# A change to a kernel

A Trainium2 kernel in Tile for eight cores. Each change is traced through the code before it is run; then its result is given, and at the end why.

## The inputs

From the reference program:

~~~python
D_MODEL = 1024
BATCH = 1
SEQ = 1024
DEPTH = 2
N_EVEN = (DEPTH + 1) // 2
N_ODD = DEPTH // 2
HEAD_DIM = 64
EPS = 1e-6
A_WIDTH = D_MODEL // 2
A_EXPAND = 128
A_HEADS = A_WIDTH // A_EXPAND
A_HEAD_V = A_WIDTH // A_HEADS
A_CHUNK = 32
B_WIDTH = D_MODEL - A_WIDTH
B_HEADS = B_WIDTH // HEAD_DIM
DILATED_PATTERNS = ((128, 1), (512, 4), (2048, 16))
B_QBLOCK = 128
EVEN_IN = 4 * A_WIDTH + 3 * B_WIDTH
C_HEADS = D_MODEL // HEAD_DIM
C_KV_HEADS = 4
C_GROUP = C_HEADS // C_KV_HEADS
C_KV_WIDTH = C_KV_HEADS * HEAD_DIM
CMP_LEN = 32
CMP_STRIDE = 16
CMP_HIDDEN = 2 * HEAD_DIM
SLC_BLOCK = 64
SLC_TOPN = 8
SLC_QBLOCK = 32
WIN = 512
WIN_QBLOCK = 128
ODD_IN = D_MODEL + 6 * C_KV_WIDTH + 3 * C_HEADS
D_FF = -(-8 * D_MODEL // (3 * 256)) * 256
kernel_name = 'hybrid_hgrn2_dilated_nsa_trunk'
_drawn_inputs = setup_float32
def setup_float32(seed: int = 0) -> dict:
    key = jax.random.key(0)
    ks = jax.random.split(key, 20)
    def nrm(k, shape, scale):
        return jax.random.normal(k, shape, jnp.float32) * scale
    def gain(k, shape):
        return 1.0 + 0.02 * jax.random.normal(k, shape, jnp.float32)
    return {
        'x': nrm(ks[0], (BATCH, SEQ, D_MODEL), 1.0),
        'attn_norm': gain(ks[1], (DEPTH, D_MODEL)),
        'ffn_norm': gain(ks[2], (DEPTH, D_MODEL)),
        'hy_w_in': nrm(ks[3], (N_EVEN, D_MODEL, EVEN_IN), D_MODEL ** -0.5),
        'hy_lb_logits': nrm(ks[4], (N_EVEN, A_WIDTH), 0.1),
        'hy_o_gain': gain(ks[5], (N_EVEN, A_WIDTH)),
        'hy_q_gain': gain(ks[6], (N_EVEN, HEAD_DIM)),
        'hy_k_gain': gain(ks[7], (N_EVEN, HEAD_DIM)),
        'hy_w_out': nrm(ks[8], (N_EVEN, D_MODEL, D_MODEL), D_MODEL ** -0.5),
        'nsa_w_in': nrm(ks[9], (N_ODD, D_MODEL, ODD_IN), D_MODEL ** -0.5),
        'nsa_q_gain': gain(ks[10], (N_ODD, HEAD_DIM)),
        'nsa_k_gain': gain(ks[11], (N_ODD, 3, HEAD_DIM)),
        'nsa_cmp_pe': nrm(ks[12], (N_ODD, 2, CMP_LEN, HEAD_DIM), 0.1),
        'nsa_cmp_w1': nrm(ks[13], (N_ODD, 2, CMP_LEN * HEAD_DIM, CMP_HIDDEN), (CMP_LEN * HEAD_DIM) ** -0.5),
        'nsa_cmp_w2': nrm(ks[14], (N_ODD, 2, CMP_HIDDEN, HEAD_DIM), CMP_HIDDEN ** -0.5),
        'nsa_w_out': nrm(ks[15], (N_ODD, D_MODEL, D_MODEL), D_MODEL ** -0.5),
        'ffn_w_gate': nrm(ks[16], (DEPTH, D_MODEL, D_FF), D_MODEL ** -0.5),
        'ffn_w_up': nrm(ks[17], (DEPTH, D_MODEL, D_FF), D_MODEL ** -0.5),
        'ffn_w_down': nrm(ks[18], (DEPTH, D_FF, D_MODEL), D_FF ** -0.5),
    }
def setup_float32(seed=0):
    import zlib
    import numpy as np
    out = dict(_drawn_inputs(seed))
    spreads = {}
    factors = {'attn_norm': 3.107,
     'ffn_norm': 2.864,
     'hy_o_gain': 5.926,
     'hy_q_gain': 8.0,
     'hy_k_gain': 8.0,
     'nsa_q_gain': 8.0,
     'nsa_k_gain': 8.0}
    for name, (base, spread) in spreads.items():
        noise = np.random.default_rng([zlib.crc32(name.encode()), seed]).standard_normal(out[name].shape)
        drawn = base * np.exp(spread * noise) if base else spread * noise
        out[name] = __import__('jax').numpy.asarray(drawn.astype(out[name].dtype))
    for name, factor in factors.items():
        out[name] = (out[name] * factor).astype(out[name].dtype)
    return out
def setup_inputs():
    return {k: jnp.asarray(v).astype(jnp.bfloat16) for k, v in setup_float32(0).items()}
~~~

## The kernel

This version passes the check below. Parts that the changes do not touch are left out, as marked.

~~~python
import numpy as np
import concourse.bass as bass
from concourse import mybir
from contextlib import ExitStack
F32, F16, BF = mybir.dt.float32, mybir.dt.float16, mybir.dt.bfloat16
U16 = mybir.dt.uint16
AF = mybir.ActivationFunctionType
OP = mybir.AluOpType
AX = mybir.AxisListType
NEG = -60000.0
EPS = 1e-6
# ... lines 12 to 18 stand in the diff
    return np.where(c > 0, np.log(np.maximum(c, 1)), NEG)
def _tables():
    t = {}
    p = np.arange(128)
    t["ident"] = np.eye(128, dtype=np.float16)
    d = np.arange(7, -1, -1)
    mrow = np.concatenate([_logm(k * 128 + p[:, None] - p[None, :]) for k in d], 1)
    t["mrow"] = mrow.astype(np.float16)
# ... lines 27 to 66 left out
    z16 = np.zeros((8, 128, 1152), np.float16)
    z32 = np.zeros((8, 128, 392), np.float32)
    for c in range(8):
# ... lines 70 to 77 left out
        for R in range(8):
# ... lines 79 to 89 left out
        for h2 in range(2):
            sel = np.zeros((128, 128), np.float16)
# ... lines 92 to 103 left out
def kernel(tc, ins, outs):
    nc = tc.nc
    V, A, T, GP, SP = nc.vector, nc.scalar, nc.tensor, nc.gpsimd, nc.sync
    tab = {k: nc.inline_tensor(v, name="tab_" + k) for k, v in _tables().items()}
    pid = SP.partition_id()
    SYNC = mybir.DependencyInfo(mybir.DependencyClass.Sync, mybir.DependencyReason.DATA)
    def dbg(name, ap):
        if DBG is not None and name in DBG:
            d = nc.dram_tensor("dbg_" + name, list(ap.shape), ap.dtype, kind="ExternalOutput")
            SP.dma_start(out=d[:], in_=ap)
    def bc(ap, shape):
        return ap.to_broadcast(list(shape))
    gate_on = [None]
    def paced(inst):
        if gate_on[0] is not None:
            tc.add_manual_dep(inst.ins, gate_on[0].ins.name, SYNC, reason="pace")
        return inst
    es = ExitStack()
    with es:
        cp = es.enter_context(tc.sbuf_pool(name="const", bufs=1))
        wp = es.enter_context(tc.sbuf_pool(name="w", bufs=11))
        sp = es.enter_context(tc.sbuf_pool(name="st", bufs=1))
        ps_pools = {}
        def psum(name, na, nb):
            st = ExitStack()
            if na:
                ps_pools["A"] = st.enter_context(tc.psum_pool(name=name + "A", bufs=na, reuse_waits="tile"))
            ps_pools["B"] = st.enter_context(tc.psum_pool(name=name + "B", bufs=nb, reuse_waits="tile"))
            return st
        def PA(shape, dt=F32):
# ... lines 134 to 139 stand in the diff
            h = max(1, shape[0] // split)
            for k in range(0, shape[0], h):
                paced(SP.dma_start(out=w[:, k:k + h, 0:n], in_=src[:, k:k + h, :]))
            return w
        def wview(name, l):
            return ins[name][l].rearrange("(k p) n -> p k n", p=128)
        NLE = "natural_log_exp_and_others"
        A.preload_act_table_set(NLE)
        ident = cp.tile([128, 128], F16, name="ident")
        identb = cp.tile([128, 128], BF, name="identb")
        xb = sp.tile([128, 1024], BF, name="xb")
# ... lines 151 to 155 left out
        SP.dma_start(out=xb[:], in_=ins["x"][0])
        SP.dma_start(out=ident[:], in_=tab["ident"][:])
        gr0 = sp.tile([16, 128], BF, name="gr0")
        gr = sp.tile([128, 128], BF, name="gr")
        GP.memset(gr[:], 0.0)
        A.dma_start(out=gr0[:], in_=ins["attn_norm"].rearrange("l (k p) -> (l k) p", p=128))
        GP.dma_start(out=gr[16:32, :], in_=ins["ffn_norm"].rearrange("l (k p) -> (l k) p", p=128))
        GP.dma_start(out=gr[32:36, :], in_=ins["hy_o_gain"][0].rearrange("(k p) -> k p", p=128))
        GP.dma_start(out=gr[36:37, 0:64], in_=ins["hy_q_gain"][:])
        GP.dma_start(out=gr[37:38, 0:64], in_=ins["hy_k_gain"][:])
        GP.dma_start(out=gr[38:39, 0:64], in_=ins["nsa_q_gain"][:])
        GP.dma_start(out=gr[39:42, 0:64], in_=ins["nsa_k_gain"][0])
# ... lines 168 to 171 left out
        ps0 = psum("p0", 2, 4)
        def filler(n):
            ps = PB([128, 512])
            for _ in range(n):
                T.matmul(ps[:], lhsT=zf[:, 0:128], rhs=zf[:], start=True, stop=True)
        filler(9)
        gc = cp.tile([128, 48], F32, name="gc")
# ... lines 179 to 189 left out
        def rstd_of(out, ss, scale):
            A.activation(out, ss, AF.Ln, bias=epst[0:ss.shape[0]], scale=scale)
            return A.activation(out, out, AF.Exp, scale=-0.5)
        def norm_T(x_ap, xh, gcol, fill=0):
            ss = sp.tile([128, 2], F32, name="ss", tag="nss", bufs=2)
            rs = sp.tile([128, 1], F32, name="rs", tag="nrs", bufs=2)
            for n in range(2):
                xs = x_ap[:, n * 512:(n + 1) * 512]
                junk = sp.tile([128, 512], F16, name="junk", tag="nj")
                if n == 0 and x_ap.dtype == BF:
                    V.scalar_tensor_tensor(xh_[:, 0:512], xs, 1.0 / 1024, xs, OP.mult, OP.mult, accum_out=ss[:, 0:1])
                else:
                    A.activation(junk[:], xs, AF.Square, scale=1.0 / 32, accum_out=ss[:, n:n + 1])
                if n == 0:
                    V.tensor_scalar(ss[:, 0:1], ss[:, 0:1], EPS, None, OP.add)
            A.activation(rs[:], ss[:, 1:2], AF.Ln, bias=ss[:, 0:1])
            A.activation(rs[:], rs[:], AF.Exp, scale=-0.5)
            dg = sp.tile([128, 128], F16, name="dg", tag="ndg")
            V.tensor_scalar(dg[:], ident[:], rs[:], None, OP.mult)
            if fill:
                filler(fill)
            hT = sp.tile([128, 8, 128], F16, name="hT", tag="hT")
            for half in range(2):
                ps = PB([128, 4, 128])
                for k in range(4):
                    kk = half * 4 + k
                    T.matmul(ps[:, k, :], lhsT=xh[:, kk * 128:(kk + 1) * 128], rhs=dg[:], start=True, stop=True)
                if half == 0:
                    V.tensor_tensor(hT[:, 0:4], ps[:], bc(gc[:, gcol:gcol + 4].unsqueeze(2), [128, 4, 128]), OP.mult)
                else:
                    for k in range(3):
# ... lines 221 to 229 stand in the diff
            sq = pool.tile([128, nh * 64], F32, name="sq", tag="sq" + tag, bufs=1)
            A.activation(sq[:], ps, AF.Square, scale=0.125)
            ss = pool.tile([128, nh], F32, name="hss", tag="hss" + tag, bufs=2)
            V.tensor_reduce(ss[:], sq[:].rearrange("p (h c) -> p h c", c=64), AX.X, OP.add)
            rstd_of(ss[:], ss[:], 1.0)
            o = pool.tile([128, nh, 64], F16, name="hn", tag="hn" + tag, bufs=2)
            V.tensor_tensor(o[:], ps.rearrange("p (h c) -> p h c", c=64),
                            bc(ss[:].unsqueeze(2), [128, nh, 64]), OP.mult)
            return o
        x1 = sp.tile([128, 1024], F32, name="x1")
        x2 = sp.tile([128, 1024], F32, name="x2")
        xh = sp.tile([128, 1024], F16, name="xh")
        xh_ = xh
        def resid(xout, ps_half, xin, n):
            s = slice(n * 512, (n + 1) * 512)
            V.tensor_tensor(xout[:, s], ps_half, xin[:, s], OP.add)
            GP.tensor_copy(xh[:, s], xout[:, s])
        def outproj_resid(order, mT_of, wch, xin, xout):
            for n in range(2):
                ps = PB([128, 512])
                for i, k in enumerate(order):
                    T.matmul(ps[:], lhsT=mT_of(k), rhs=wch[n][:, k, :], start=(i == 0), stop=(i == 7))
                resid(xout, ps[:], xin, n)
        def ffn_gu(pool, l, xin, down, sp_=lambda c: 4):
            hT, last = norm_T(xin[:], xh, 16 + 8 * l, fill=4)
            with tc.issue_after(last.ins):
# ... lines 256 to 258 left out
            for c in range(6):
# ... lines 260 to 271 left out
                V.tensor_tensor(act[:, c * 4:c * 4 + nf, :], sg[:, 0:nf, :], up_[:, 0:nf, :], OP.mult)
# ... lines 273 to 276 left out
        def exchange(groups, pace=False):
            pairs = [(o, s) for o, s, _ in groups]
            with tc.collective(replica_groups=G8, shared_outs=[o for o, _ in pairs], sems=len(pairs)) as cc:
                incs = []
                for i, (o, s, kind) in enumerate(groups):
                    if kind == "a2a":
                        incs.append(cc.remote_dma_broadcast_einops(o, s, remote_sem=cc.sems[i], rearrange="R p S f -> S p R f"))
                    else:
                        incs.append(cc.remote_dma_broadcast_einops(o, s, remote_sem=cc.sems[i], repeat="R p f -> S p R f"))
                if pace:
                    gate_on[0] = cc.last_trigger
                for i, (o, s) in enumerate(pairs):
                    cc.wait_inc(cc.sems[i], incs[i], acquire=[o])
        z16 = sp.tile([128, 1152], F16, name="z16")
        z32 = sp.tile([128, 392], F32, name="z32")
        ov = sp.tile([128, 16], BF, name="ov")
        ovf = sp.tile([128, 16], F32, name="ovf")
        QS = sp.tile([128, 8, 256], F16, name="QS")
        QW = sp.tile([128, 8, 256], F16, name="QW")
        KS = sp.tile([128, 8, 128], F16, name="KS")
        KW = sp.tile([128, 8, 128], F16, name="KW")
        KC = sp.tile([128, 64], F16, name="KC")
        slp = sp.tile([64, 4, 128], F16, name="slp")
        vS = sp.tile([128, 8, 66], F16, name="vS")
# ... lines 301 to 307 stand in the diff
            GP.memset(t[:], 0.0)
        with tc.sbuf_pool(name="l0", bufs=1, reuse_waits="tile") as lp:
            hT, _ = norm_T(xb[:], xb, 0)
            mrow = lp.tile([128, 1024], F16, name="mrow")
            Vd = lp.tile([128, 8, 66], F16, name="Vd")
            GP.memset(Vd[:, :, 64:66], 1.0)
            levels = lp.tile([128, 8, 128], U16, name="levels")
# ... lines 315 to 318 left out
            SP.dma_start(out=QK[64:66].rearrange("p a b c -> p (a b c)"),
                         in_=tab["aug0"][bass.ds(pid, 1)].rearrange("o p f -> (o p) f"))
            SP.dma_start(out=mrow[:], in_=tab["mrow"][:])
            e0s = lp.tile([64, 8, 2, 128], F16, name="e0s")
            e0v = lp.tile([128, 8, 64], F16, name="e0v")
            def qk_tr(i, qn):
                for half in range(2):
                    tps = PB([64, 4, 128], F16)
                    for h in range(4):
                        T.transpose(tps[:, h, :], qn[:, half * 4 + h, :], ident[:])
                    o = e0s[:, half * 4:half * 4 + 4, i, :]
                    if half == 0:
                        V.tensor_scalar(o, tps[:], gc[0:64, 36 + i:37 + i], None, OP.mult)
                    else:
                        A.activation(o, tps[:], AF.Copy, scale=gc[0:64, 36 + i:37 + i])
# ... lines 334 to 380 left out
            def g_kh():
                tps = PB([128, 4, 128], F16)
# ... lines 383 to 459 left out
            def d_a(i):
                nb = i + 1
                ps = PA([128, 8, 128]) if i >= 4 else PB([128, 4, 128])
                for c0 in range(0, nb, 4):
                    c1 = min(nb, c0 + 4)
# ... lines 465 to 473 left out
            def d_c(i):
                nb = i + 1
                ps2 = PA([128, 8, 128])
                for c0 in range(0, nb, 4):
                    c1 = min(nb, c0 + 4)
# ... lines 479 to 540 left out
            with tc.collective(replica_groups=G8, shared_outs=[Ur[:], QK[0:64], Vd[:, :, 0:64]], sems=3) as cc:
                inc = [cc.remote_dma_broadcast_einops(QK[0:64].rearrange("p r a f -> p r (a f)"),
                                                      e0s[:].rearrange("p s a f -> p s (a f)"), remote_sem=cc.sems[1],
                                                      rearrange="R p S f -> S p R f"),
                       cc.remote_dma_broadcast_einops(Vd[:, :, 0:64], e0v[:], remote_sem=cc.sems[2],
# ... lines 546 to 549 left out
                inc.append(cc.remote_dma_broadcast_einops(Ur[:], Us[:], remote_sem=cc.sems[0], repeat="R p f -> S p R f"))
                gate_on[0] = cc.last_trigger
                for i_, o in ((1, QK[0:64]), (2, Vd[:, :, 0:64]), (0, Ur[:])):
                    cc.wait_inc(cc.sems[i_], inc[(i_ + 2) % 3], acquire=[o])
# ... lines 554 to 560 left out
            extra = {0: [lambda: g_lv(7)], 1: [lambda: g_lv(6), g_w], 2: [lambda: g_lv(5)], 3: [lambda: g_lm(7), lambda: g_lv(4)],
# ... lines 562 to 603 left out
        SP.dma_start(out=z16[:], in_=tab["z16"][bass.ds(pid, 1)].rearrange("o p f -> (o p) f"))
        SP.dma_start(out=z32[:], in_=tab["z32"][bass.ds(pid, 1)].rearrange("o p f -> (o p) f"))
        SP.dma_start(out=ovf[:], in_=tab["ov"][:])
        GP.tensor_copy(ov[:], ovf[:])
        for q in (QS, QW):
            SP.dma_start(out=q[65:67].rearrange("p a b -> p (a b)"),
                         in_=tab["qaug"][bass.ds(pid, 1)].rearrange("o p f -> (o p) f"))
        SP.dma_start(out=KS[64:128].rearrange("p a b -> p (a b)"), in_=tab["kaug_s"][:])
        SP.dma_start(out=KW[64:67].rearrange("p a b -> p (a b)"), in_=tab["kaug_w"][:])
        SP.dma_start(out=KC[64:67, :], in_=tab["kaug_c"][:])
        for i in range(2):
            SP.dma_start(out=w2[:, i], in_=ins["nsa_cmp_w2"][0, i])
        SP.dma_start(out=peb[:], in_=ins["nsa_cmp_pe"][0].rearrange("i l c -> (i l) c"))
        ps0.close()
        ps0 = psum("p0b", 0, 8)
        with tc.sbuf_pool(name="f0", bufs=1, reuse_waits="tile") as fp:
            yps = [PB([128, 512]) for _ in range(2)]
            wd0 = ins["ffn_w_down"][0].rearrange("(f p) n -> p f n", p=128)
            def down0(act, c, nf):
                tds = [wchunk(wd0[:, c * 4:c * 4 + 4, :], shape=(4, 1024))]
                if nf > 4:
                    tds.append(wchunk(wd0[:, 20:22, :], shape=(2, 1024)))
# ... lines 626 to 629 left out
                    T.matmul(yps[n2][:], lhsT=act[:, c * 4 + f, :], rhs=tds[f // 4][:, f % 4, n2 * 512:(n2 + 1) * 512],
                             start=(c == 0 and f == 0), stop=(c == 4 and f == 5))
            _, last = ffn_gu(fp, 0, x1, down0, lambda c: 8 if c in (1, 2) else 4)
            with tc.issue_after(last.ins):
                A.preload_act_table_set(NLE)
            for n in range(2):
                resid(x2, yps[n][:], x1, n)
        dbg("x2", x2[:])
        with tc.sbuf_pool(name="l1", bufs=1, reuse_waits="tile") as lp:
            CK = lp.tile([64, 8, 128], F16, name="CK")
            CV = lp.tile([64, 8, 128], F16, name="CV")
            Gx = lp.tile([128, 8, 16], F16, name="Gx")
# ... lines 642 to 660 stand in the diff
            e1g = lp.tile([128, 8, 16], F16, name="e1g")
            GP.memset(e1g[:], 0.0)
            def t4(src):
                tps = [PB([64, 4, 128], F16) for _ in range(2)]
                for t in tps:
                    for h in range(4):
# ... lines 667 to 677 stand in the diff
                    for h in range(4):
                        T.transpose(tps[:, h, :], qn[:, g * 4 + h, :], ident[:])
                    for hh in range(2):
                        o = e1q[:, (c * 2 + g) * 2:(c * 2 + g) * 2 + 2, hh * 2:hh * 2 + 2, :].rearrange("p z b t -> p b z t")
                        i_ = tps[:, hh:4:2, :].rearrange("p b (z t) -> p b z t", z=2)
                        if g == 0:
                            V.tensor_scalar(o, i_, gc[0:64, 38:39], None, OP.mult)
                        else:
                            A.activation(o, i_, AF.Copy, scale=gc[0:64, 38:39])
            def v_evac(kind, ps):
# ... lines 688 to 753 stand in the diff
            he = lp.tile([128, 2, 64], F32, name="he")
            st = {}
            def k_h(i):
                if i == 0:
                    st["h"] = PB([128, 2, 64])
# ... lines 759 to 767 stand in the diff
                    A.activation(e_, e_, AF.Exp, scale=-1.0)
                    V.tensor_scalar(e_, e_, 1.0, None, OP.add)
                    V.reciprocal(e_, e_)
                    GP.tensor_tensor(hid[:, :, 0:63], e_, h_, OP.mult)
            def k_k():
                kps = PB([64, 64])
                T.matmul(kps[:], lhsT=hid[:, 0], rhs=w2[:, 0, :], start=True, stop=True)
                ksq = lp.tile([64, 64], F32, name="ksq")
                kss = lp.tile([64, 1], F32, name="kss")
                A.activation(ksq[:], kps[:], AF.Square, scale=0.125, accum_out=kss[:])
                rstd_of(kss[:], kss[:], 1.0)
                A.activation(kcn[:], kps[:], AF.Copy, scale=kss[:])
            def k_t():
                ktp = PB([64, 64], F16)
                T.transpose(ktp[:], kcn[:], ident[0:64, 0:64])
                A.activation(KC[0:64, :], ktp[:], AF.Copy, scale=gc[0:64, 39:40])
            def k_v():
                vps = PB([128, 128])
                T.matmul(vps[0:64, 0:64], lhsT=hid[:, 1], rhs=w2[:, 1, :], start=True, stop=True)
# ... lines 787 to 798 stand in the diff
                for h2 in range(2):
                    T.matmul(gtp[:], lhsT=z16[:, 896 + h2 * 128:1024 + h2 * 128], rhs=Gx[:, :, h2 * 6:6 + h2 * 6],
                             start=(h2 == 0), stop=(h2 == 1))
                V.tensor_copy(gt[:].rearrange("p r c a -> p r (c a)"), gtp[:])
            ow = lp.tile([128, 8, 128], F32, name="ow")
            owr = lp.tile([128, 8, 2, 66], F32, name="owr")
# ... lines 805 to 844 stand in the diff
                    T.transpose(mt[:, hh, :], it.nm[:, hh, :], ident[:])
                A.copy(it.Q[64:65, it.R, :], mt[64:65].rearrange("p a b -> p (a b)"))
            def s_c(it):
                js = it.js
                PT = lp.tile([128, 8, 256], F16, name="PT", tag="PT1", bufs=3)
                for c0 in range(0, len(js), 4):
                    c1 = min(len(js), c0 + 4)
                    ps = PA([128, 4, 256])
                    for b0 in range(c0, c1, 2):
                        b1 = min(c1, b0 + 2)
                        mm = []
                        for b in range(b0, b1):
                            mm.append((b, it.K[0:it.kr, js[b], :], it.Q[0:it.kr, it.R, :], False))
                        if it.tail and b0 == 0:
                            mm.append((0, ident[:], bc(wmaskT.unsqueeze(1), [128, 4, 64]), True))
                        if b1 == len(js):
                            mm.append((b1 - 1, ident[:], bc(cmaskT.unsqueeze(1), [128, 4, 64]), True))
                        for q, (b, l_, r_, is3) in enumerate(mm):
                            o = ps[:, b - c0, :]
                            if is3:
                                o = o.rearrange("p (h t) -> p h t", h=4)
                            T.matmul(o, lhsT=l_, rhs=r_, start=(q == 0), stop=(q == len(mm) - 1))
                    A.activation(PT[:, c0:c1, :], ps[:, 0:c1 - c0, :], AF.Exp)
                it.PT = PT
            def s_d(it):
                js, R = it.js, it.R
                ops = PB([128, 2, 66])
                for hh in range(2):
                    for q, j in enumerate(js):
# ... lines 874 to 903 left out
            def c_scores(b):
# ... lines 905 to 907 left out
                for r in range(4):
                    R = b * 4 + r
# ... lines 910 to 923 left out
            def c_tr(b):
                ptp = PB([128, 4, 128], BF)
                for r in range(4):
                    R = b * 4 + r
                    T.transpose(ptp[:, r, :], pc[:, 2 * R:2 * R + 2, :].rearrange("p a n -> p (a n)"), identb[:])
                A.copy(PcT[:, b * 4:b * 4 + 4], ptp[:])
            def c_top():
                ips = PB([64, 4, 16])
                for r in range(4):
                    for h2 in range(2):
                        T.matmul(ips[:, r, :], lhsT=PcT[:, 4 + r, h2 * 64:(h2 + 1) * 64], rhs=ov[:], start=(h2 == 0), stop=(h2 == 1))
                imp = lp.tile([64, 4, 16], F32, name="imp")
                z3 = z32[0:64, 8:392].rearrange("p (k r m) -> p k r m", k=3, r=8)[:, :, 4:8]
                V.scalar_tensor_tensor(imp[:], ips[:], 1e-37, z3[:, 0], OP.max, OP.mult)
                V.tensor_tensor(imp[:], imp[:], z3[:, 1], OP.add)
# ... lines 939 to 943 left out
                V.tensor_scalar(rep[:], rep[:], 1e38, NEG, OP.is_lt, OP.mult)
                V.tensor_tensor(slp[:, :, 96:112], rep[:], z3[:, 2], OP.min)
            def c_stp():
                stp = PB([128, 4, 64], F16)
                for r in range(4):
                    T.transpose(stp[:, r, :], slp[:, r, :], ident[0:64, 0:64])
                qs4 = QS[:].rearrange("p r (h t) -> p r h t", h=4)
                for r in (3, 2, 1, 0):
                    A.copy(qs4[96:112, 4 + r], bc(stp[96:112, r].unsqueeze(1), [16, 4, 64]))
            def c_out(b):
                cps = PB([128, 4, 128])
                for r in range(4):
                    T.matmul(cps[:, r, :], lhsT=PcT[:, b * 4 + r, :], rhs=VC[:], start=True, stop=True)
                s4 = slice(b * 4, b * 4 + 4)
                A.copy(oc[:, s4], cps[:])
                GP.tensor_tensor(oc[:, s4].rearrange("p r (a c) -> p r a c", a=2), oc[:, s4].rearrange("p r (a c) -> p r a c", a=2),
                                 bc(gt[:, s4, 0, :].unsqueeze(3), [128, 4, 2, 64]), OP.mult)
            def c_add(b):
# ... lines 962 to 972 stand in the diff
            n_ = len(items)
            for s_ in range(n_ + 4):
# ... lines 975 to 981 stand in the diff
                        f()
                if 2 <= s_ <= n_ + 1:
                    s_b(items[s_ - 2])
                if 3 <= s_ <= n_ + 2:
                    s_c(items[s_ - 3])
                if s_ >= 4:
                    s_d(items[s_ - 4])
            dbg("cmb", cmb[:].rearrange("p a b -> p (a b)"))
            x2s = lp.tile([128, 8, 128], F16, name="x2s")
            for half in range(2):
                tps = PB([128, 4, 128], F16)
                rs = slice(4 - half * 4, 8 - half * 4)
                for r in range(4):
                    T.transpose(tps[:, r, :], cmb[:, rs.start + r, :], ident[:])
                if half:
                    V.tensor_copy(x2s[:, rs], tps[:])
                else:
                    A.copy(x2s[:, rs], tps[:])
            x2b = [lp.tile([128, 8, 64], F16, name="x2b%d" % b) for b in range(2)]
            exchange([(x2b[b][:], x2s[:, :, b * 64:b * 64 + 64], "a2a") for b in range(2)])
            wo = wview("nsa_w_out", 0)
            wch = [wchunk(wo[:, :, 0:512]), wchunk(wo[:, :, 512:1024])]
            x2v = [x2b[b][:].rearrange("p (g z) t -> p g (z t)", g=4) for b in range(2)]
            filler(14)
            outproj_resid([0, 2, 4, 6, 1, 3, 5, 7], lambda k: x2v[k % 2][:, k // 2], wch, x2, x1)
        ps1.close()
        dbg("x3", x1[:])
        ps2_ = psum("p2", 0, 8)
        with tc.sbuf_pool(name="f1", bufs=1, reuse_waits="tile") as fp:
            cols = [(0, 256), (256, 512), (512, 768), (768, 896), (896, 1024)]
            fin = [fp.tile([128, b_ - a_], BF, name="fin%d" % q) for q, (a_, b_) in enumerate(cols)]
            ev = [fp.tile([128, 8, 256], BF, name="ev%d" % q) for q in range(4)]
            evs = [e[:] for e in ev[:3]] + [ev[3][:, :, 0:128], ev[3][:, :, 128:256]]
            act, _ = ffn_gu(fp, 1, x1, lambda *a: None)
            wd1 = ins["ffn_w_down"][1].rearrange("(f p) n -> p f n", p=128)
            tds = []
            for c in range(6):
                nf = 4 if c < 5 else 2
                tds.append(wchunk(wd1[:, c * 4:c * 4 + nf, :], shape=(nf, 1024)))
            with tc.collective(replica_groups=G8, shared_outs=evs, sems=5) as cc:
                for q, (a_, b_) in enumerate(cols):
                    s = slice(a_, b_)
                    yps = PB([128, b_ - a_])
                    for f in range(22):
                        T.matmul(yps[:], lhsT=act[:, f, :], rhs=tds[f // 4][:, f % 4, s], start=(f == 0), stop=(f == 21))
                    V.tensor_tensor(fin[q][:], yps[:], x1[:, s], OP.add)
                    inc = cc.remote_dma_broadcast_einops(evs[q], fin[q][:], remote_sem=cc.sems[q], repeat="R p f -> S p R f")
                    cc.wait_inc(cc.sems[q], inc, acquire=[evs[q]])
            for q in range(4):
                a_, b_ = q * 256, q * 256 + 256
                SP.dma_start(out=outs[0][0][:, a_:b_].rearrange("(r p) f -> p r f", p=128), in_=ev[q][:])
        ps2_.close()
~~~

## The check

Each version is built for the chip and then run in the instruction-level simulator with its race detector on. The run must end, and the outputs must be finite and agree with the reference within bounds. A version can fail by a data race, a semaphore race, a deadlock, NaN or inf, wrong values, a read of memory that it has not written, or a refusal by the build. The simulator fills memory that was never written with NaN and refuses most reads of bytes that still belong to an earlier tile. Tile gives a tile its slot at its first write; tiles of one tag take their slots in the order in which the code first writes them, while other ready work may be reordered; a deadlock over slots is found when the kernel is built.

## Change 1, to the kernel above

~~~diff
--- before.py
+++ after.py
@@ -12,7 +12,9 @@
 G8 = [list(range(8))]
 DBG = None
 def input_shard_spec():
-    return {"x": (None, ("core_a", "core_b", "hbm"), None)}
+    ax = ("core_a", "core_b", "hbm")
+    return {"x": (None, ax, None), "nsa_cmp_w1": (None, None, ax, None),
+            "nsa_cmp_pe": (None, None, ax, None)}
 def _logm(d):
     c = ((d >= 0) & (d <= 128)).astype(np.int64)
     c = c + ((d >= 0) & (d <= 512) & (d % 4 == 0)) + ((d >= 0) & (d % 16 == 0))
@@ -134,6 +136,9 @@
             return ps_pools["A"].tile(shape, dt, name="A", tag="A")
         def PB(shape, dt=F32):
             return ps_pools["B"].tile(shape, dt, name="B", tag="B")
+        def PX(shape):
+            return PA(shape) if px[0] else PB(shape)
+        px = [False]
         def wchunk(src, shape=(8, 512), n=None, split=4):
             w = wp.tile([128, shape[0], shape[1]], BF, name="w", tag="w")
             n = n or shape[1]
@@ -221,9 +226,9 @@
                         last = A.activation(hT[:, 4 + k], ps[:, k], AF.Copy, scale=gc[:, gcol + 4 + k:gcol + 5 + k])
                     V.tensor_scalar(hT[:, 7], ps[:, 3], gc[:, gcol + 7:gcol + 8], None, OP.mult)
             return hT, last
-        def proj_tok(hT, w, n=512):
-            ps = PB([128, 512])
-            for k in range(8):
+        def proj_tok(hT, w, n=512, ps=None, ks=range(8)):
+            ps = ps or PX([128, 512])
+            for k in ks:
                 T.matmul(ps[:, 0:n], lhsT=hT[:, k, :], rhs=w[:, k, 0:n], start=(k == 0), stop=(k == 7))
             return ps
         def headnorm(pool, ps, nh, tag):
@@ -301,7 +306,7 @@
         vW = sp.tile([128, 8, 66], F16, name="vW")
         nmt = [sp.tile([128, 2, 128], F16, name="nm%d" % i) for i in range(6)]
         w2 = sp.tile([128, 2, 64], BF, name="w2")
-        peb = sp.tile([64, 64], BF, name="peb")
+        peb = sp.tile([8, 64], BF, name="peb")
         QK = sp.tile([128, 8, 2, 128], F16, name="QK")
         GP.memset(QK[64:128], 0.0)
         for t in nmt:
@@ -642,19 +647,20 @@
             w1i = wview("nsa_w_in", 0)
             def w1c(c0, n=512):
                 return wchunk(w1i[:, :, c0:c0 + n], n=n)
-            wq0, wq1, wkw, wks, wkc, wgg = w1c(0), w1c(512), w1c(2048), w1c(1536), w1c(1024), w1c(2560, 48)
-            w1 = []
-            def load_w1(i):
-                w = wp.tile([64, 32, 128], BF, name="w", tag="w")
-                for q in range(2):
-                    paced(SP.dma_start(out=w[:, q * 16:q * 16 + 16],
-                                       in_=ins["nsa_cmp_w1"][0, i, q * 1024:q * 1024 + 1024].rearrange("(l c) m -> c l m", c=64)))
-                w1.append(w)
-            load_w1(0)
-            load_w1(1)
+            w1m = QK[0:64].rearrange("p a b c -> p (a b c)").bitcast(BF)[:, 0:1024]
+            for i in range(2):
+                SP.dma_start(out=w1m[:, i * 512:i * 512 + 512].rearrange("c (l m) -> c l m", l=4),
+                             in_=ins["nsa_cmp_w1"][0, i].rearrange("(l c) m -> c l m", c=64))
+            wq0, wq1, wkw, wkc, wks, wgg = w1c(0), w1c(512), w1c(2048), w1c(1024), w1c(1536), w1c(2560, 48)
+            w1a = [wp.tile([64, 8, 512], BF, name="w", tag="w") for _ in range(2)]
+            def w1(i, l):
+                return w1a[i][:, l // 4, l % 4 * 128:l % 4 * 128 + 128]
             cmask, cmaskT = z16[:, 0:128], z16[:, 128:192]
             wmask, wmaskT = z16[:, 192:320], z16[:, 320:384]
-            hT, _ = norm_T(x2[:], xh, 8, fill=9)
+            filler(9)
+            ps0.close()
+            ps1 = psum("p1", 3, 2)
+            hT, _ = norm_T(x2[:], xh, 8)
             e1q = lp.tile([64, 8, 4, 64], F16, name="e1q")
             e1k = lp.tile([64, 8, 4, 128], F16, name="e1k")
             e1v = lp.tile([128, 2, 8, 64], F16, name="e1v")
@@ -667,11 +673,12 @@
                         T.transpose(t[:, h, :], src[:, h, :], ident[:])
                 return tps
             def kev(tps, kind, scale):
-                A.activation(e1k[:, 0:8:2, kind, :], tps[0][:], AF.Copy, scale=1.0 if scale is None else scale)
+                r_ = A.activation(e1k[:, 0:8:2, kind, :], tps[0][:], AF.Copy, scale=1.0 if scale is None else scale)
                 if scale is None:
-                    V.tensor_copy(e1k[:, 1:8:2, kind, :], tps[1][:])
+                    v_ = V.tensor_copy(e1k[:, 1:8:2, kind, :], tps[1][:])
                 else:
-                    V.tensor_scalar(e1k[:, 1:8:2, kind, :], tps[1][:], scale, None, OP.mult)
+                    v_ = V.tensor_scalar(e1k[:, 1:8:2, kind, :], tps[1][:], scale, None, OP.mult)
+                return r_, v_
             def q_evac(c, qn):
                 for g in range(2):
                     tps = PB([64, 4, 128], F16)
@@ -688,66 +695,123 @@
                 src = ps[:, 256:512].rearrange("p (g c) -> p g c", g=4)
                 V.tensor_copy(e1v[:, kind, 0:8:2], src)
                 A.copy(e1v[:, kind, 1:8:2], src)
+            class Item:
+                pass
+            def item(sel, R, n):
+                it = Item()
+                it.sel, it.R, it.nm = sel, R, nmt[n % 6]
+                it.Q, it.K, it.vt = (QS, KS, vS) if sel else (QW, KW, vW)
+                it.kr = 128
+                it.tail = not sel and R >= 4
+                it.js = list(range(R - 4 if it.tail else 0, R + 1))
+                return it
+            def s_a(it, hhs=(0, 1), after=None):
+                js, n = it.js, len(it.js)
+                per = 4 if n <= 4 else 8
+                ps = None
+                for hh in hhs:
+                    if n > 4 or hh == 0:
+                        ps = PA([128, 2 if n <= 4 else 1, per, 128])
+                    h0 = hh if n <= 4 else 0
+                    lq = it.Q[0:it.kr, it.R, hh * 128:(hh + 1) * 128]
+                    for c0 in range(0, n, 4):
+                        c1 = min(n, c0 + 4)
+                        adds = []
+                        if it.tail and c0 == 0:
+                            adds.append((0, wmask))
+                        if c1 == n:
+                            adds.append((c1 - 1, cmask))
+                        T.matmul(ps[:, h0, c0:c1, :], lhsT=lq, rhs=it.K[0:it.kr, js[c0]:js[c1 - 1] + 1, :], start=True, stop=not adds)
+                        for q, (b, m) in enumerate(adds):
+                            T.matmul(ps[:, h0, b, :], lhsT=ident[:], rhs=m, start=False, stop=(q == len(adds) - 1))
+                    if n > 4:
+                        with tc.issue_after(after.ins) if after else ExitStack():
+                            red = V.tensor_reduce(it.nm[:, hh, 64:65], ps[:, 0, 0:n, :].rearrange("p a b -> p (a b)"), AX.X, OP.max, negate=True)
+                if n <= 4:
+                    red = V.tensor_reduce(it.nm[:, :, 64:65].rearrange("p h o -> p (h o)"), ps[:, :, 0:n, :].rearrange("p h a b -> p h (a b)"),
+                                          AX.X, OP.max, negate=True)
+                return red
+            order = [(False, R) for R in (7, 3, 6, 2, 5, 1, 4, 0)] + [(True, R) for R in (3, 2, 1, 7, 6, 5, 4, 0)]
+            items = [item(b_, R, n) for n, (b_, R) in enumerate(order)]
+            for it in items:
+                it.direct = it in items[-3:]
+            peT = lp.tile([64, 8], BF, name="peT")
+            def k_pe():
+                pps = PB([64, 8], BF)
+                T.transpose(pps[:], peb[:], identb[0:8, 0:8])
+                V.tensor_copy(peT[:], pps[:])
+            def k_b():
+                bps = PB([128, 2])
+                for i in range(2):
+                    for l in range(4):
+                        T.matmul(bps[:, i:i + 1], lhsT=w1m[:, i * 512 + l * 128:i * 512 + l * 128 + 128],
+                                 rhs=peT[:, i * 4 + l:i * 4 + l + 1], start=(l == 0), stop=(l == 3))
+                V.tensor_copy(e1g[:, :, 12:16].bitcast(F32), bc(bps[:].unsqueeze(1), [128, 8, 2]))
+            px[0] = True
             psq0 = proj_tok(hT, wq0)
             qn0 = headnorm(lp, psq0[:], 8, "0")
             psq1 = proj_tok(hT, wq1)
             qn1 = headnorm(lp, psq1[:], 8, "0")
+            k_pe()
             ps_w = proj_tok(hT, wkw)
+            k_b()
             kwn = headnorm(lp, ps_w[:, 0:256], 4, "1")
-            v_evac(1, ps_w)
             q_evac(0, qn0)
-            ps_s = proj_tok(hT, wks)
-            ksn = headnorm(lp, ps_s[:, 0:256], 4, "1")
+            pskc = proj_tok(hT, wkc, ks=range(4))
             q_evac(1, qn1)
-            kev(t4(kwn), 1, gc[0:64, 41:42])
+            proj_tok(hT, wkc, ps=pskc, ks=range(4, 8))
+            kl, _ = kev(t4(kwn), 1, gc[0:64, 41:42])
+            ccs = lp.tile([128, 8, 64], F16, name="ccs")
+            with tc.issue_after(kl.ins):
+                v_evac(1, ps_w)
+                A.copy(ccs[:].rearrange("p a b -> p (a b)"), pskc[:])
             e1qf = e1q[:].rearrange("p s h t -> p s (h t)")
-            outs_ = [KW[0:64], QW[0:64], vW[:, :, 0:64], KS[0:64], QS[0:64], vS[:, :, 0:64], CK[:], CV[:], Gx[:]]
+            outs_ = [QW[0:64], KW[0:64], vW[:, :, 0:64], w1a[0][:], w1a[1][:], CK[:], CV[:], QS[0:64], KS[0:64], vS[:, :, 0:64], Gx[:]]
             with tc.collective(replica_groups=G8, shared_outs=outs_, sems=len(outs_)) as cc:
                 incs = []
                 def send(src):
                     incs.append(cc.remote_dma_broadcast_einops(outs_[len(incs)], src, remote_sem=cc.sems[len(incs)],
                                                                rearrange="R p S f -> S p R f"))
-                for s_ in (e1k[:, :, 1, :], e1qf, e1v[:, 1]):
+                for s_ in (e1qf, e1k[:, :, 1, :], e1v[:, 1]):
                     send(s_)
-                pskc = proj_tok(hT, wkc)
-                v_evac(0, ps_s)
-                kev(t4(ksn), 0, gc[0:64, 40:41])
+                for i in range(2):
+                    incs.append(cc.remote_dma_broadcast_einops(w1a[i][:], w1m[:, i * 512:i * 512 + 512], remote_sem=cc.sems[3 + i],
+                                                               repeat="R p f -> S p R f"))
+                ps_s = proj_tok(hT, wks)
+                ksn = headnorm(lp, ps_s[:, 0:256], 4, "1")
+                A.copy(e1v[:, 0].rearrange("p (g z) c -> p g z c", z=2), bc(ps_s[:, 256:512].rearrange("p (g c) -> p g c", g=4).unsqueeze(2), [128, 4, 2, 64]))
+                for i in range(2):
+                    cc.wait_inc(cc.sems[i], incs[i], acquire=[outs_[i]])
+                kev(t4(ccs[:, 0:4]), 2, None)
+                send(e1k[:, :, 2, :])
                 ps = proj_tok(hT, wgg, n=48)
-                for s_ in (e1k[:, :, 0, :], e1qf, e1v[:, 0]):
-                    send(s_)
-                ccs = lp.tile([128, 8, 64], F16, name="ccs")
-                A.copy(ccs[:].rearrange("p a b -> p (a b)"), pskc[:])
                 ge = lp.tile([128, 48], F32, name="ge")
                 V.tensor_scalar(ge[:], ps[:, 0:48], -40.0, None, OP.max)
-                for i in range(2):
-                    kev(t4(ccs[:, i * 4:i * 4 + 4]), 2 + i, None)
-                    send(e1k[:, :, 2 + i, :])
+                t_c = t4(ccs[:, 4:8])
+                _, vl = kev(t_c, 3, None)
+                send(e1k[:, :, 3, :])
+                s_a(items[0], (0,), vl)
+                s_a(items[0], (1,), vl)
+                _, vl = kev(t4(ksn), 0, gc[0:64, 40:41])
+                for s_ in (e1qf, e1k[:, :, 0, :], e1v[:, 0]):
+                    send(s_)
                 A.activation(ge[:], ge[:], AF.Exp, scale=-1.0)
-                V.tensor_scalar(ge[:], ge[:], 1.0, None, OP.add)
-                V.reciprocal(ge[:], ge[:])
-                for z in range(2):
-                    for h2 in range(2):
-                        V.tensor_copy(e1g[:, z:8:2, h2 * 6:h2 * 6 + 6].rearrange("p g (c a) -> p g c a", c=3),
-                                      ge[:].rearrange("p (c g a b) -> p g c a b", c=3, g=4, a=2)[:, :, :, h2, :])
+                red = s_a(items[1])
+                with tc.issue_after(red.ins):
+                    V.tensor_scalar(ge[:], ge[:], 1.0, None, OP.add)
+                    V.reciprocal(ge[:], ge[:])
+                    for z in range(2):
+                        for h2 in range(2):
+                            V.tensor_copy(e1g[:, z:8:2, h2 * 6:h2 * 6 + 6].rearrange("p g (c a) -> p g c a", c=3),
+                                          ge[:].rearrange("p (c g a b) -> p g c a b", c=3, g=4, a=2)[:, :, :, h2, :])
                 send(e1g[:])
                 gate_on[0] = cc.last_trigger
-                for i, o in enumerate(outs_):
+                for i, o in list(enumerate(outs_))[2:]:
                     cc.wait_inc(cc.sems[i], incs[i], acquire=[o])
-            peT = lp.tile([64, 64], BF, name="peT")
             pbias = lp.tile([128, 2], F32, name="pbias")
             kcn = lp.tile([64, 64], F16, name="kcn")
             VC = lp.tile([128, 128], BF, name="VC")
             GP.memset(VC[:], 0.0)
-            def k_pe():
-                pps = PB([64, 64], BF)
-                T.transpose(pps[:], peb[:], identb[0:64, 0:64])
-                V.tensor_copy(peT[:], pps[:])
-            def k_b(i):
-                bps = PB([128, 2])
-                for l in range(32):
-                    T.matmul(bps[:, 0:1], lhsT=w1[i][:, l, :], rhs=peT[:, i * 32 + l:i * 32 + l + 1],
-                             start=(l == 0), stop=(l == 31))
-                V.tensor_copy(pbias[:, i:i + 1], bps[:, 0:1])
             hid = lp.tile([128, 2, 64], F16, name="hid")
             GP.memset(hid[:, :, 63:64], 0.0)
             hb = lp.tile([128, 2, 64], F32, name="hb")
@@ -759,9 +823,10 @@
                 cps = st["h"]
                 flat = (CK, CV)[i][:].rearrange("p r f -> p (r f)")
                 for l in range(32):
-                    T.matmul(cps[:, i, 0:63], lhsT=w1[i][:, l, :], rhs=flat[:, l:l + 16 * 62 + 1:16],
+                    T.matmul(cps[:, i, 0:63], lhsT=w1(i, l), rhs=flat[:, l:l + 16 * 62 + 1:16],
                              start=(l == 0), stop=(l == 31))
                 if i == 1:
+                    V.tensor_reduce(pbias[:], Gx[:, :, 12:16].bitcast(F32).rearrange("p r i -> p i r"), AX.X, OP.add)
                     h_, e_ = hb[:, :, 0:63], he[:, :, 0:63]
                     V.tensor_tensor(h_, cps[:, :, 0:63], bc(pbias[:].unsqueeze(2), [128, 2, 63]), OP.add)
                     GP.tensor_scalar(e_, h_, -40.0, None, OP.max)
@@ -787,12 +852,6 @@
                 T.matmul(vps[64:128, 64:128], lhsT=hid[:, 1], rhs=w2[:, 1, :], start=True, stop=True)
                 A.copy(VC[0:64, 0:64], vps[0:64, 0:64])
                 A.copy(VC[64:128, 64:128], vps[64:128, 64:128])
-            k_pe()
-            k_b(0)
-            k_b(1)
-            filler(4)
-            ps0.close()
-            ps1 = psum("p1", 3, 2)
             gt = lp.tile([128, 8, 3, 2], F32, name="gt")
             def k_g():
                 gtp = PB([128, 8, 6])
@@ -805,40 +864,6 @@
             osr = lp.tile([128, 8, 2, 66], F32, name="osr")
             cmb = lp.tile([128, 8, 128], F16, name="cmb")
             oc = lp.tile([128, 8, 128], F32, name="oc")
-            class Item:
-                pass
-            def item(sel, R, n):
-                it = Item()
-                it.sel, it.R, it.nm = sel, R, nmt[n % 6]
-                it.Q, it.K, it.vt = (QS, KS, vS) if sel else (QW, KW, vW)
-                it.kr = 128
-                it.tail = not sel and R >= 4
-                it.js = list(range(R - 4 if it.tail else 0, R + 1))
-                return it
-            def s_a(it):
-                js, n = it.js, len(it.js)
-                per = 4 if n <= 4 else 8
-                ps = None
-                for hh in range(2):
-                    if n > 4 or hh == 0:
-                        ps = PA([128, 2 if n <= 4 else 1, per, 128])
-                    h0 = hh if n <= 4 else 0
-                    lq = it.Q[0:it.kr, it.R, hh * 128:(hh + 1) * 128]
-                    for c0 in range(0, n, 4):
-                        c1 = min(n, c0 + 4)
-                        adds = []
-                        if it.tail and c0 == 0:
-                            adds.append((0, wmask))
-                        if c1 == n:
-                            adds.append((c1 - 1, cmask))
-                        T.matmul(ps[:, h0, c0:c1, :], lhsT=lq, rhs=it.K[0:it.kr, js[c0]:js[c1 - 1] + 1, :], start=True, stop=not adds)
-                        for q, (b, m) in enumerate(adds):
-                            T.matmul(ps[:, h0, b, :], lhsT=ident[:], rhs=m, start=False, stop=(q == len(adds) - 1))
-                    if n > 4:
-                        V.tensor_reduce(it.nm[:, hh, 64:65], ps[:, 0, 0:n, :].rearrange("p a b -> p (a b)"), AX.X, OP.max, negate=True)
-                if n <= 4:
-                    V.tensor_reduce(it.nm[:, :, 64:65].rearrange("p h o -> p (h o)"), ps[:, :, 0:n, :].rearrange("p h a b -> p h (a b)"),
-                                    AX.X, OP.max, negate=True)
             def s_b(it):
                 mt = PB([128, 2, 128], F16)
                 for hh in range(2):
@@ -962,11 +987,7 @@
                 s4 = slice(b * 4, b * 4 + 4)
                 s_f(owr, ow, 2, s4)
                 GP.tensor_tensor(ow[:, s4], ow[:, s4], oc[:, s4], OP.add)
-            order = [(False, R) for R in (7, 3, 6, 2, 5, 1, 4, 0)] + [(True, R) for R in (3, 2, 1, 7, 6, 5, 4, 0)]
-            items = [item(b_, R, n) for n, (b_, R) in enumerate(order)]
-            for it in items:
-                it.direct = it in items[-3:]
-            extra = {2: [lambda: k_h(0), lambda: k_h(1)], 3: [k_g], 4: [k_k], 5: [k_t, k_v],
+            extra = {2: [lambda: k_h(0)], 3: [lambda: k_h(1), k_g], 4: [k_k], 5: [k_t, k_v],
                      6: [lambda: c_scores(1), lambda: c_soft(1)], 7: [lambda: c_scores(0)],
                      8: [lambda: c_tr(1), lambda: c_soft(0)], 9: [c_top], 10: [lambda: c_tr(0)], 11: [c_stp, lambda: c_out(0)],
                      12: [lambda: c_out(1), lambda: c_add(0)], 13: [lambda: c_add(1)]}
@@ -975,7 +996,7 @@
                 if s_ == 11:
                     for f in extra[s_]:
                         f()
-                if s_ < n_:
+                if 2 <= s_ < n_:
                     s_a(items[s_])
                 if s_ != 11:
                     for f in extra.get(s_, []):
~~~

### Trace

1. The hunks in order.
 - `input_shard_spec` adds shards of `nsa_cmp_w1` on axis 2 (2048/8 = 256 rows per core) and of `nsa_cmp_pe` on axis 2 (32/8 = 4 rows per core).
 - `PX`/`px` pick PA or PB. `proj_tok` gains `ps` and `ks`.
 - `peb` shrinks from [64, 64] to [8, 64].
 - `w1m` is a bf16 view of `QK[0:64]`. `w1a` is two tiles of tag "w", filled by a broadcast. `load_w1` goes. Weight order becomes wkc before wks.
 - `ps0.close()` and `ps1 = psum("p1", 3, 2)` move ahead of `norm_T`.
 - `kev` returns its instructions. Item, `s_a`, `order`, `items`, `k_pe`, `k_b` move up.
 - The exchange grows from 9 to 11 outputs, with early waits for 0 and 1, and `s_a` of items 0 and 1 inside it.
 - `pbias` becomes a sum over `Gx[:, :, 12:16]`. `extra` moves `k_h(1)`; the `s_a` loop starts at 2.

2. Shard shapes. `ins["nsa_cmp_w1"][0, i]` is [256, 128]; "(l c) m -> c l m" with c=64 gives l = 4, so [64, 4, 128]. The target `w1m[:, i*512:i*512+512]` split at l=4 is [64, 4, 128]. `nsa_cmp_pe[0]` becomes [2, 4, 64], "(i l) c" is [8, 64], equal to `peb`. The axis tuple is the one already used for x on axis 1, so rank r holds w1 rows 256r..256r+255, that is l = 4r..4r+3. Shapes agree.

3. The `QK` alias. QK is F16 [128, 8, 2, 128], 2048 elements per partition; bitcast to BF keeps 2048 and `[:, 0:1024]` fits. QK is in `sp` and lives for the whole kernel. Could the w1 DMA overwrite layer 0 queries? The writes go through the same tile, so they wait for layer 0's readers. Could a remote write of layer 0 land late? The layer 0 `cc.wait_inc(..., acquire=[o])` precedes the reads of QK[0:64], and the new write follows those reads in the dependency order. Other cores write this QK only during that exchange. Closed by that acquire.

4. PSUM sizes. PA tiles: `PA([128, 8, 128])` F32 is 4096 bytes, two banks. Three A slots use 6 banks, two B slots use 2; total 8. `PX([128, 512])` is 2 KiB within a slot padded to the maximum. `filler(9)` uses PB of ps0 ("p0b", 0, 8), then `ps0.close()`. Is every ps0 tile finished in use? `yps` was read by `resid`, before. Closed.

5. Deadlock over B slots with nb=2. `norm_T` takes one PB per half, each released by hT evacuations. `t4` allocates two PB tiles at once: with h loops writing t0 then t1. Two slots suffice when earlier B tiles are released.
 - Order of first PB writes: norm_T 2, k_pe 1, k_b 1, q_evac(0) 2, q_evac(1) 2, t4(kwn) 2, t4(ccs lo) 2, t4(ccs hi) 2, t4(ksn) 2. Every one of them has its evacuation emitted directly after it, except `t_c = t4(ccs[:, 4:8])`, whose `kev` is the next line.
 - `kev(t4(kwn))` writes e1k; no wait on a later tile.

6. Deadlock over A slots, na=3. Order: psq0, psq1, ps_w, pskc, ps_s, wgg ps, s_a(0) hh0, s_a(0) hh1, s_a(1).
 - psq0 is freed by headnorm; psq1 by headnorm; ps_w by headnorm and `v_evac(1, ps_w)`; pskc takes slot 0 after psq0 frees.
 - `v_evac(1, ps_w)` and the ccs copy sit in `tc.issue_after(kl.ins)`, where kl is the ACT half of kev(t4(kwn)). kl needs kwn (ps_w's headnorm, done) and B slots, freed by q_evac(1), which needs qn1 from psq1. No dependence on ps_s. The block orders only instructions on kl's engine, ACT.
 - ps_s may take psq1's slot (slot 1), then wgg ps takes ps_w's after v_evac. wgg ps is freed by V.tensor_scalar into ge. s_a(0) hh0 takes pskc's slot, freed by A.copy to ccs. Each is progress without a cycle.
 - `s_a(items[0], ..., vl)`: the reduce on V is issued after vl, the V half of kev(t_c); that needs ccs only. Fine.

7. The wp slots, bufs=11. Tag "w" earlier held [128, 8, 512] BF, 8192 bytes; `w1a` [64, 8, 512] is also 8192 bytes. A slot is given at first write. Six w1c tiles are written by DMA; w1a's data come by the remote broadcast. Later wch (2) come after. Live: 6 + 2 = 8 out of 11.
 - But a remote write lands at the address of w1a[i] on every core, and must be the same on all cores; the program is one, so addresses agree.
 - Could another core write w1a while this core's earlier tile (an FFN down weight) is still read? `shared_outs=outs_` names `w1a[0][:]`, as it names lp tiles such as CK, which also reuse space; the collective's ready signal covers declared outputs. The page on Tile mentions ready signals that the peers wait for. With the names in outs_, the guard extends to them.
 - Is the first-write order kept? w1a is allocated after the six loads and first written after them in code; wch come later. The ready signal needs w1a's slots, released by layer 0 weights, which need no peers of this exchange. Closed.

8. Broadcast layout. `repeat="R p f -> S p R f"` places sender R's [64, 512] in `w1a[i][:, R, :]`. Reading `w1(i, l)` gives row l//4, columns l%4*128: l = 4R + l'. This matches step 2. The DMA source w1m [64, 512] is bf16, w1a is BF. 64 partitions are used by CK's exchange too.

9. Sent order against `outs_`: 0 QW ← e1qf; 1 KW ← e1k kind 1; 2 vW ← e1v[1]; 3, 4 w1a by explicit append; 5 CK ← kind 2; 6 CV ← kind 3; 7 QS ← e1qf; 8 KS ← kind 0; 9 vS ← e1v[0]; 10 Gx ← e1g. `send` uses len(incs): 3 sends, then 2 appends give 5, kind 2 → 5, kind 3 → 6, then 7, 8, 9, 10. Eleven in all; waits 0, 1 early, `[2:]` late. Each semaphore is waited once.

10. Early reads. `s_a(items[0])`: order begins (False, 7), tail, js 3..7, n = 5, so per = 8, PA [128, 1, 8, 128] is 4096 bytes. It reads QW[0:128], KW[0:128]; rows 0–63 were acquired by the waits. Rows 64–67 come from table DMAs and the rest from the earlier memsets, all before. Masks from z16. nm memset earlier. items[1] is (False, 3), n = 4. Both use only Q and K. 

11. Is a wait inside the collective block followed by more sends a deadlock? Each core sends 0–4 before its waits 0, 1. Sends 5–10 need local data; the wait for peers' 0 and 1 needs peers' sends of 0 and 1, issued before any wait. Later triggers sit behind the wait on whichever queue, yet no core's sends 0, 1 depend on it. The final collective in f1 also mixes sends and waits, one pair per column. Closed.

12. `k_b`. bps [128, 2]: columns i=0 and 1, each a start...stop group; group 1's start clears bits of the bank after group 0 ended, and data stay. The copy writes `e1g[:, :, 12:16].bitcast(F32)`: 4 F16 = 8 bytes = 2 F32; offset 12*2 = 24 bytes, row pitch 32, both 4-aligned. Shape [128, 8, 2] matches the broadcast. e1g memset occurs first in code. The exchange writes `send(e1g[:])` as "R p S f": each core S receives R's partial in Gx[:, R, 12:16]. `tensor_reduce` over r on "p i r" gives [128, 2]: sum over ranks of 4 l's each = 32 l's. Pbias column i matches the hidden. Precision: f32 through F16 tiles moved by DMA as bytes; but finite checks? The F16 reinterpretation of F32 bits may look like NaN, yet copies carry bytes.

13. Does anything read Gx[12:16] as F16? `k_g` takes `h2*6:6+h2*6`, columns 0..11. Closed. 

14. `k_pe`: transpose of [8, 64] BF into [64, 8] BF PSUM with identb[0:8, 0:8]; 8 elements even, unit step. peT column i*4+l is used in k_b, matching "(i l)". lhsT w1m is 64 partitions starting at 0, peT the same. `peb` was loaded in the layer 0 tail.

15. The e1qf source is sent twice, to QW and QS, unchanged. e1k kinds are separate columns; v_evac(0) is replaced by an A.copy of "p (g z) c" with z innermost, equal to the even and odd copies. The `ps = ps or PX(...)` line takes the truth of a tile; pskc is a tile object and defaults to true unless it defines a length of 0. For `PX([128, 512])` in the call with ps given, it is not allocated. ks=range(4) leaves the group open; q_evac(1) transposes go to B banks, other banks.

16. `px[0]` stays True; proj_tok has no later caller printed. `vl` use: `with tc.issue_after(after.ins) if after else ExitStack()` tests an instruction's truth; the same default applies. In `s_a(items[1])` n = 4 and `red` is bound. V ops on ge follow red, which needs KW only.

17. gate_on and loads. The w1m DMA is not paced. `gate_on[0]` from layer 0 paces wchunks; w1m loads on SP follow. The remaining question is SBUF: QK re-use frees no tile and the lp loss is small: peT shrinks, and Item code adds nothing. `e1g` read of kb's write before `send` is ordered by the tile.

18. Forecast. The riskiest new access is peers' writes into `w1a`, whose slots held layer 0 weights; `shared_outs=outs_` naming both tiles closes it. The early `s_a` reads are closed by the waits on 0 and 1. No fault was established, so a pass is the forecast; what remains is collective scheduling that is not printed.

Verdict before the run: it passes the check (chance of passing: 70 in 100).

### Result

The version produced NaN or inf.

~~~text
concourse.bass_interp.WorkerFailure: Worker process crashed during simulation: 1 (exit code 1), 2 (exit code 1), 3 (exit code 1), 4 (exit code 1), 5 (exit code 1), 6 (exit code 1), 7 (exit code 1), 8 (exit code 1)
Worker 1 raised bass_rust.NonfiniteError: e1g_1606 has 5 nan elements, 0.244140625%
(The other workers' errors are in this exception's `raised`, and on stderr.)
~~~

## Trying a fix

Worker 1 reports 5 NaN elements, 0.244140625%, in `e1g`: the operand has 2048 elements, which is 128 x 16, the F16 slice for one receiver in `send(e1g[:])`. The other seven workers crashed too, but their messages are not printed. In the change, `k_b` stores two F32 partial sums through `e1g[:, :, 12:16].bitcast(F32)`, and the send reads them as F16. A low half of an F32 is arbitrary bits and is an F16 NaN or inf when its five exponent bits are all ones, about 1 in 32; the slice has 256 low halves, so 5 fits. Step 12 raised this and dismissed it because copies carry bytes, but the operand is tested in its declared dtype. The exchange must read and write these bytes as F32; changing the view keeps the sums exact. `w1m` is written and read as BF, so it lacks this slip.

~~~diff
--- before.py
+++ after.py
@@ -767,5 +767,5 @@
                 A.copy(ccs[:].rearrange("p a b -> p (a b)"), pskc[:])
             e1qf = e1q[:].rearrange("p s h t -> p s (h t)")
-            outs_ = [QW[0:64], KW[0:64], vW[:, :, 0:64], w1a[0][:], w1a[1][:], CK[:], CV[:], QS[0:64], KS[0:64], vS[:, :, 0:64], Gx[:]]
+            outs_ = [QW[0:64], KW[0:64], vW[:, :, 0:64], w1a[0][:], w1a[1][:], CK[:], CV[:], QS[0:64], KS[0:64], vS[:, :, 0:64], Gx[:].bitcast(F32)]
             with tc.collective(replica_groups=G8, shared_outs=outs_, sems=len(outs_)) as cc:
                 incs = []
@@ -805,5 +805,5 @@
                             V.tensor_copy(e1g[:, z:8:2, h2 * 6:h2 * 6 + 6].rearrange("p g (c a) -> p g c a", c=3),
                                           ge[:].rearrange("p (c g a b) -> p g c a b", c=3, g=4, a=2)[:, :, :, h2, :])
-                send(e1g[:])
+                send(e1g[:].bitcast(F32))
                 gate_on[0] = cc.last_trigger
                 for i, o in list(enumerate(outs_))[2:]:
~~~

Both ends become [128, 8, 8] F32 over the same bytes. Columns 12 to 15 are then real finite floats. The gates pair up as F32 whose upper half is a finite F16, at most 0x7BFF, below the F32 NaN exponent at 0x7F80. `k_g` still reads only F16 columns 0 to 11. No space or count changes. The risks are a bitcast output in `shared_outs` and `acquire`, and later faults that this crash hid, such as the early `s_a`. Chance of passing: 82 in 100.

The patched version passed the check.

The run confirms that the float32 view of the exchange ends the report; the two changed lines were not tested apart, and the patched version was not run on a chip. The patch only quiets the check: the same bytes move, and nothing is given up. "must read and write these bytes as F32" is too strong, since an integer view would do too. "its declared dtype" should be the view's: the tile stays `F16`.

## Why change 1 failed

The check for finite values reads an operand in the dtype of the view that an instruction takes, whatever was stored there. The rule comes from the message and from the run that passed once the send took a float32 view. Before the change, columns 12:16 of `e1g` held only the zeros of its memset beside F16 gates, so the F16 send was finite.

On a chip nothing would be harmed: only the checker objects.

The trace in hindsight. Step 12 reached the place and dismissed it: "The F16 reinterpretation of F32 bits may look like NaN, yet copies carry bytes." That holds for the bytes, but the check goes by the dtype of the operand's view, and `send(e1g[:])` takes an F16 one. Step 13 asked only whether compute reads columns 12:16 as F16, and left out the send of all of `e1g`.

Step 11 treats the waits as queue instructions ("Later triggers sit behind the wait on whichever queue"). By default `cc.wait_inc` executes nothing and holds no engine; later accesses to the acquired buffers wait. Its conclusion of no deadlock there stands.

Two harmless slips stand elsewhere. Step 10 gives table rows 64–67, while the printed DMAs fill rows 65 and 66 of `QW` and 64 to 66 of `KW`. Step 16 says that `red` needs `KW` only, while `s_a` reads `QW` as well.

Step 18's "No fault was established" follows from step 12's dismissal.

To carry over. When a change packs float32 bits into columns of a 16-bit float tile through `bitcast`, check the dtype of every later view of those bytes, a send's included: this simulator's finite check can see NaN in the 16-bit halves, while a float32 view of finite values has none.
